# Batched product of attention weights and values over 96 heads

A Trainium2 kernel in Tile, and a series of changes to it. Each change is traced through the code, then its result is given.

The kernel treats the 96 heads as 24 groups of four and runs two units per group, each loaded by Pool DMAs that cast the attention weights to bf16 in `abf`. PE transposes pairs of bf16 values as fp32 words through `ident`, and DVE and ACT copy the results from four PSUM banks into `at`. Once per group, matmuls with `spread` redistribute v from `vr` over all partitions into `vbf`, and eight matmuls per product accumulate in two further banks. DVE and ACT copy each product into `ot`, PE transposes it back one unit later, and ACT (with DVE for half of the last unit) writes it into `osb`, a ring of ten group slots that Pool and SP store to `out`. Inside one critical section the order between engines is written by hand, mostly with semaphore counts.

## The reference

~~~python
import numpy as np
def setup_inputs():
    batch, n_heads, seq, head_dim = 8, 12, 1024, 64
    return {
        "attn_weights": np.random.randn(batch, n_heads, seq, seq).astype(np.float32),
        "v": np.random.randn(batch, n_heads, seq, head_dim).astype(np.float32),
    }
def reference(attn_weights: np.ndarray, v: np.ndarray) -> np.ndarray:
    return np.einsum('bhqs,bhsd->bhqd', attn_weights, v).astype(np.float32)
import numpy as _np_drawn
_drawn = setup_inputs
def setup_inputs():
    _np_drawn.random.seed(5946337)
    return _drawn()
~~~

## The kernel

This version passes the check below.

~~~python
from contextlib import ExitStack
import concourse.bass as bass
import concourse.tile as tile
from concourse import bass_utils, mybir
from concourse.bass import ds, ts
from concourse._compat import with_exitstack
@with_exitstack
def kernel_body(
    ctx: ExitStack,
    tc: tile.TileContext,
    attn_weights: bass.AP,
    v: bass.AP,
    out: bass.AP,
):
    nc = tc.nc
    fp32 = mybir.dt.float32
    bf16 = mybir.dt.bfloat16
    PE, DVE, ACT = (getattr(mybir.EngineType, x) for x in ("PE", "DVE", "Activation"))
    B, H, Q, S = attn_weights.shape
    D = v.shape[-1]
    NH = B * H
    P = 128
    VH = 4
    VP = P // VH
    G = Q // VP // 2
    GH = G // 2
    HP = P // 2
    KW = S // (2 * P)
    SB = S // P
    VB = S // VP // SB
    NV = NH // VH
    NU = 2 * NV
    HELD_FROM = NV - 8
    BY_SYNC = NV - 4
    NO = 8 + 2
    V_SLOT = 4
    HALVED = NU - 2
    TOGETHER = 8
    BURSTS = {8: ((0, 8),), 16: ((8, 2), (10, 6))}
    def slot(q):
        return q % NO
    attn_q = attn_weights.rearrange("b (hq four) (p r) s -> (b hq) (four p) (r s)", four=VH, p=VP)
    out_q = out.rearrange("b (hq four) (p r) d -> (b hq) (four p) (r d)", four=VH, p=VP)
    out_h = out.rearrange("b h q d -> (b h) q d")
    def out_n(q, fours):
        return out_h[ds(q * VH, fours * VH)].rearrange(
            "(n four) (p r) d -> (four p) n (r d)", four=VH, p=VP
        )
    v_2 = v.rearrange("b h q d -> (b h) q d").rearrange(
        "(hq two four) (p r) d -> hq (four p) two (r d)", two=2, four=VH, p=VP
    )
    def on_dve(g):
        return g % 8 in (0, 2, 4, 5, 7)
    def count_of(g):
        return sum(on_dve(x) == on_dve(g) for x in range(g + 1))
    PER_DVE = sum(on_dve(g) for g in range(G))
    PER_ACT = G - PER_DVE
    sem = tc.alloc_semaphore
    sb = lambda name, shape, dt: nc.alloc_sbuf_tensor(name, shape, dt).ap()
    ident = sb("ident", [P, P], fp32)
    spread = sb("spread", [P, VB, P], bf16)
    abf = [sb(f"abf{i}", [P, G, S], bf16) for i in range(2)]
    at = sb("at", [P, G, KW, P, 2], bf16)
    vr = sb("vr", [P, 2, VB, SB * D], bf16)
    vbf = sb("vbf", [P, SB, VH, D], bf16)
    ot = sb("ot", [P, GH, P], fp32)
    osb = sb("osb", [P, NO, 2 * G, D], fp32)
    v32 = osb[:, ds(V_SLOT, 2)].rearrange("p n r d -> p n (r d)")
    bank = [nc.alloc_psum_tensor(f"bank{i}", [P, 512], fp32).ap() for i in range(8)]
    pt = [b.rearrange("p (k j) -> p k j", k=KW) for b in bank[:4]]
    po = bank[4:6]
    px = bank[6:8]
    s_abf = [sem(f"s_abf{i}") for i in range(2)]
    s_second = {n: sem(f"s_second{n}") for n in range(HALVED, NU)}
    s_v0, s_v = sem("s_v0"), sem("s_v")
    s_osb = sem("s_osb")
    s_held, s_end = sem("s_held"), sem("s_end")
    s_t = {True: sem("s_t_dve"), False: sem("s_t_act")}
    s_sp, s_m = sem("s_sp"), sem("s_m")
    s_back = sem("s_back")
    s_cp = [sem(f"s_cp{g}") for g in range(G - 4)]
    s_last, s_ot, s_vbf = sem("s_last"), sem("s_ot"), sem("s_vbf")
    s_out, s_fin = sem("s_out"), sem("s_fin")
    s_const, s_vr = sem("s_const"), sem("s_vr")
    s_half, s_free = sem("s_half"), sem("s_free")
    nc.sync.dma_start(out=v32[:, 0], in_=v_2[0][:, 0])
    with tc.tile_critical(sync_engine=mybir.EngineType.Pool, no_gpsimd_drain=True):
        pe = nc.tensor
        def transpose_g(a, g, n):
            if g >= 4:
                pe.wait_ge(s_cp[g - 4], n)
            words = a[:, g].bitcast(fp32).rearrange("p (c k) -> p k c", k=KW)
            for k in range(KW):
                last = pe.matmul(
                    out=pt[g % 4][:, k],
                    lhsT=words[:, k],
                    rhs=ident,
                    is_transpose=True,
                    start=(k == 0),
                    stop=(k == KW - 1),
                )
            last.then_inc(s_t[on_dve(g)])
        def spread_v(two, banks):
            for h, ps in enumerate(banks):
                rows = ds(h * VP, VP)
                for b in range(VB):
                    last = pe.matmul(
                        out=ps,
                        lhsT=spread[rows, b],
                        rhs=vr[rows, two, b],
                        start=(b == 0),
                        stop=(b == VB - 1),
                    )
                last.then_inc(s_sp)
        def transpose_back(parts=((0, 4, px[0]), (4, 4, px[1]))):
            for j0, jn, ps in parts:
                for j in range(jn):
                    last = pe.matmul(
                        out=ps[:, ds(j * P, P)],
                        lhsT=ot[:, j0 + j],
                        rhs=ident,
                        is_transpose=True,
                        start=(j == 0),
                        stop=(j == jn - 1),
                    )
                last.then_inc(s_back)
        def multiply(outs, h, half):
            n = 0
            for kw in range(KW):
                for par in range(2):
                    last = pe.matmul(
                        out=outs,
                        lhsT=vbf[:, 2 * kw + par, h],
                        rhs=at[:, ds(half * GH, GH), kw, ds(h * VP, VP), par],
                        start=(n == 0),
                        stop=(n == SB - 1),
                    )
                    n += 1
            return last
        def pe_unit(i, n, both, loaded, it):
            pe.wait_ge(*loaded)
            for g in range(G):
                if g == GH:
                    pe.wait_ge(s_half, n)
                transpose_g(abf[i], g, n)
            pe.wait_ge(s_ot, both)
            if i == 0:
                pe.wait_ge(s_vr, it)
                odd = pe.snap((it - 1) % 2)
                with pe.If(odd > 0):
                    spread_v(1, po + px)
                with pe.Else():
                    spread_v(0, po + px)
                pe.wait_ge(s_vbf, it * 4)
            transpose_back()
            pe.wait_ge(s_last, both)
            for hp in range(2):
                for h in range(2):
                    for half in range(2):
                        outs = po[hp][ds(half * D, D), ds(h * GH * VP, GH * VP)]
                        last = multiply(outs, 2 * hp + h, half)
                last.then_inc(s_m)
        pe.wait_ge(s_const, 3 + VH)
        with nc.Fori(1, NV + 1, 1, engines=(PE,)) as it:
            loaded = pe.snap(it * 16)
            second = pe.snap(it * 2)
            first = pe.snap(second - 1)
            both = pe.snap(it * 4)
            pe_unit(0, first, pe.snap(both - 2), (s_abf[0], loaded), it)
            pe_unit(1, second, both, (s_abf[1], loaded), it)
        pe.wait_ge(s_ot, 2 * (NU + 1))
        transpose_back()
        def engine(dve):
            eng = nc.vector if dve else nc.scalar
            copy = nc.vector.tensor_copy if dve else nc.scalar.copy
            per = PER_DVE if dve else PER_ACT
            e = 0 if dve else 1
            def spread_copy(h, ps, count):
                eng.wait_ge(s_sp, count)
                copy(
                    out=vbf[:, :, h], in_=ps.rearrange("p (k d) -> p k d", k=SB)
                ).then_inc(s_vbf)
            def back_copy(rows, j0, jn, ps, count):
                eng.wait_ge(s_back, count)
                return copy(
                    out=rows.rearrange("p (half j) d -> p j half d", half=2)[:, ds(j0, jn)],
                    in_=ps[:, ds(0, jn * P)].rearrange("p (j half d) -> p j half d", half=2, d=D),
                )
            def rows_of(n):
                return osb[:, slot(n // 2), ds(n % 2 * G, G)]
            def back_copies(rows, count, free=None):
                if free is not None:
                    eng.wait_ge(s_free, free)
                for k in range(2):
                    last = back_copy(rows, 4 * k, 4, px[k], count + k + 1)
                last.then_inc(s_out)
            def copy_g(g, count):
                eng.wait_ge(s_t[dve], count)
                ins = copy(
                    out=at[:, g].rearrange("c k j two -> c (k j two)"),
                    in_=bank[g % 4].bitcast(bf16),
                )
                if g < G - 4:
                    ins.then_inc(s_cp[g])
                elif g == (G - 1 if dve else G - 2):
                    ins.then_inc(s_last)
            def product(count):
                eng.wait_ge(s_m, count)
                copy(
                    out=ot.rearrange("c j (h p) -> c h j p", h=VH)[:, ds(2 * e, 2)],
                    in_=po[e].rearrange("c (h j p) -> c h j p", h=2, j=GH),
                ).then_inc(s_ot)
            mine = [g for g in range(G) if on_dve(g) == dve]
            def unit(n, base, rows, free):
                of_t, of_sp, of_back, of_m = base
                for g in mine:
                    copy_g(g, of_t + (n * per + count_of(g)))
                if n % 2 == 0:
                    spread_copy(e, po[e], of_sp + (2 * n + e + 1))
                    spread_copy(2 + e, px[e], of_sp + (2 * n + e + 3))
                if not dve:
                    back_copies(rows, of_back + 2 * n, free)
                product(of_m + (2 * n + e + 1))
            un = 4
            with nc.Fori(1, NU // un + 1, 1, engines=(DVE if dve else ACT,)) as it:
                base = [eng.snap(it * (un * k) - un * k) for k in (per, 2, 2, 2)]
                if dve:
                    for n in range(un):
                        unit(n, base, None, None)
                else:
                    first = eng.snap((it * 2 - 2) % NO)
                    second = eng.snap((it * 2 - 1) % NO)
                    before = eng.snap((it * 2 + (NO - 3)) % NO)
                    free = eng.snap(it + 0)
                    for n, q in enumerate((before, first, first, second)):
                        rows = osb[:, ds(q, 1), ds((n - 1) % 2 * G, G)].rearrange(
                            "p one r d -> p (one r) d"
                        )
                        unit(n, base, rows, free if n == 1 else None)
            k = 1 - e
            back_copy(rows_of(NU - 1), 4 * k, 4, px[k], 2 * NU + k + 1).then_inc(s_fin)
        nc.vector.memset(ident, 0.0).then_inc(s_const)
        nc.vector.memset(spread, 0.0).then_inc(s_const)
        for h in range(2):
            nc.vector.memset(ot[:, :, ds(h * HP, HP)], 0.0).then_inc(s_ot)
        for half in range(2):
            last = nc.vector.tensor_copy(
                out=vr[:, 0, ds(half * (VB // 2), VB // 2)].rearrange("p b x -> p (b x)"),
                in_=v32[:, 0, ds(half * (SB * D * VB // 2), SB * D * VB // 2)],
            )
        last.then_inc(s_vr)
        engine(True)
        engine(False)
        nc.scalar.wait_ge(s_held, 16 * (BY_SYNC - HELD_FROM) // 2)
        pool = nc.gpsimd
        def load_attn(n):
            pieces = [(0, G)] if n < HALVED else [(0, GH), (GH, GH)]
            for g0, gn in pieces:
                pool.dma_start(
                    out=abf[n % 2][:, ds(g0, gn)].rearrange("p g s -> p (g s)"),
                    in_=attn_q[n // 2][:, ds((n % 2 * G + g0) * S, gn * S)],
                ).then_inc(s_abf[n % 2] if g0 == 0 else s_second[n], 16)
        def load_v(iv):
            pool.dma_start(
                out=vr.rearrange("p two b x -> p two (b x)"), in_=v_2[iv]
            ).then_inc(s_v, 16)
        def store(q, fours, eng, done):
            eng.wait_ge(s_out, 2 * (q + fours) + 1)
            at_slot = osb[:, ds(slot(q), fours)].rearrange("p n r d -> p n (r d)")
            eng.dma_start(
                out=out_n(q, fours), in_=at_slot,
                **({"single_packet": True} if eng is pool and fours == 2 else {}),
            ).then_inc(done, 16)
        def store_2(q):
            store(q, 2, pool, s_held)
        load_attn(0)
        load_attn(1)
        tc.wait_critical_data_deps()
        pool.wait_ge(s_const, 2)
        pool.affine_select(
            out=ident,
            in_=ident,
            compare_op=mybir.AluOpType.not_equal,
            fill=1.0,
            base=0,
            pattern=[[-1, P]],
            channel_multiplier=1,
        ).then_inc(s_const)
        for h in range(VH):
            pool.wait_ge(s_const, h + 3)
            pool.affine_select(
                out=spread[ds(h * VP, VP)],
                in_=spread[ds(h * VP, VP)],
                compare_op=mybir.AluOpType.not_equal,
                fill=1.0,
                base=0,
                pattern=[[1, VB], [-1, P]],
                channel_multiplier=VB,
            ).then_inc(s_const)
        for n in range(NU - 2):
            q, i = n // 2, n % 2
            if i == 0 and q % 2 == 1 and q + 1 < NV:
                pool.wait_ge(s_sp, 4 * (q + 1))
                load_v((q + 1) // 2)
            pool.wait_ge(s_t[True], (n + 1) * PER_DVE)
            load_attn(n + 2)
            if n == 0:
                pool.wait_ge(s_v0, 16)
                pool.tensor_copy(
                    out=vr[:, 1].rearrange("p b x -> p (b x)"), in_=v32[:, 1]
                ).then_inc(s_vr)
            if i == 0 and q % TOGETHER == 0 and 0 < q <= HELD_FROM:
                for q0, fours in BURSTS[q]:
                    store(q0, fours, pool, s_osb)
        for q in range(HELD_FROM, BY_SYNC, 2):
            store_2(q)
        pool.drain()
        nc.sync.dma_start(out=v32[:, 1], in_=v_2[0][:, 1]).then_inc(s_v0, 16)
        nc.sync.sem_inc(s_free, NO // 2)
        nc.sync.sem_inc(s_half, HALVED)
        for k in range(1, NV // 2):
            nc.sync.wait_ge(s_v, 16 * k)
            nc.sync.sem_inc(s_vr, 2)
            stored = 2 * (k - 1)
            if stored % TOGETHER == 0 and 0 < stored <= HELD_FROM:
                nc.sync.wait_ge(s_osb, 16 * sum(len(BURSTS[x]) for x in BURSTS if x <= stored))
                nc.sync.sem_inc(s_free, TOGETHER // 2)
        for n in range(HALVED, NU):
            nc.sync.wait_ge(s_second[n], 16)
            nc.sync.sem_inc(s_half)
        nc.sync.wait_ge(s_osb, 16 * sum(len(x) for x in BURSTS.values()))
        store(NV - 4, 2, nc.sync, s_end)
        store(NV - 2, 1, nc.sync, s_end)
        nc.sync.wait_ge(s_fin, 2)
        nc.sync.wait_ge(s_out, NU)
        nc.sync.dma_start(
            out=out_q[NV - 1], in_=osb[:, slot(NV - 1)].rearrange("p r d -> p (r d)")
        ).then_inc(s_end, 16)
        landed = nc.scalar.alloc_register("landed")
        nc.scalar.reg_mov(landed, 16 * 3)
    tc.keep_in_program_order(nc.scalar.wait_ge(s_end, nc.scalar.snap(landed)))
    tc.keep_in_program_order(nc.scalar.sem_inc(s_end, 1))
_INS = ['attn_weights', 'v']
_OUTS = [((8, 12, 1024, 64), 'float32')]
def kernel(**inputs):
    import numpy as _np
    import concourse.bacc as _bacc
    import concourse.tile as _tile
    from concourse import mybir as _mybir
    from concourse.bass_utils import run_bass_kernel_spmd as _run
    nc = _bacc.Bacc("TRN2", target_bir_lowering=False, num_devices=1)
    arrays, args = {}, []
    for name in _INS:
        a = _np.ascontiguousarray(inputs[name])
        if a.dtype.kind in "iu":
            a = a.astype(_np.int64)
        arrays[f"in_{name}_dram"] = a
        args.append(nc.dram_tensor(f"in_{name}_dram", a.shape, _mybir.dt.from_np(a.dtype), kind="ExternalInput").ap())
    for i, (shape, dtype) in enumerate(_OUTS):
        dt = _mybir.dt.from_np(_np.dtype(dtype))
        args.append(nc.dram_tensor(f"out_{i}_dram", shape, dt, kind="ExternalOutput").ap())
    with _tile.TileContext(nc) as tc:
        kernel_body(tc, *args)
    r = _run(nc, [arrays], core_ids=[0])
    got = tuple(r.results[0][f"out_{i}_dram"] for i in range(len(_OUTS)))
    return got[0]
~~~

## The check

Each version is built for the chip and then run in the instruction-level simulator with its race detector on. The run must end, and the outputs must be finite and agree with the reference within bounds. A version can fail by a data race (a PSUM bank conflict among them), a semaphore race, a deadlock, NaN or inf, wrong values, a read of memory that it has not written, or a refusal by the build. The simulator fills memory that was never written with NaN and refuses most reads of bytes that still belong to an earlier tile. Tile gives a tile its slot at its first write; tiles of one tag take their slots in the order in which the code first writes them, while other ready work may be reordered; a deadlock over slots is found when the kernel is built.

## Change 1, to the kernel above

~~~diff
--- before.py
+++ after.py
@@ -337,7 +337,7 @@
             out=out_q[NV - 1], in_=osb[:, slot(NV - 1)].rearrange("p r d -> p (r d)")
         ).then_inc(s_end, 16)
         landed = nc.scalar.alloc_register("landed")
-        nc.scalar.reg_mov(landed, 16 * 3)
+        nc.scalar.reg_mov(landed, 16 * 5)
     tc.keep_in_program_order(nc.scalar.wait_ge(s_end, nc.scalar.snap(landed)))
     tc.keep_in_program_order(nc.scalar.sem_inc(s_end, 1))
 _INS = ['attn_weights', 'v']
~~~

The change raises the value moved into the scalar register `landed`, which the closing `wait_ge` on `s_end` uses, from 48 to 80. Two things are to be checked: whether the DMAs that increment `s_end` bring it to the value in `landed`, and whether the waits on `s_held` and `s_end` together cover every store that no other wait covers.

Three DMAs carry `s_end`, all on SP: `store(NV - 4, 2, nc.sync, s_end)` for groups 20 and 21, `store(NV - 2, 1, nc.sync, s_end)` for group 22, and the last `dma_start` into `out_q[NV - 1]` for group 23. Each adds 16, so they bring it to 48. The only other increment is `nc.scalar.sem_inc(s_end, 1)`, kept in program order behind the wait on the same engine. The wait now asks for 80.

The other stores have their own waits. SP waits for `s_osb` at 48, three burst stores, groups 0 to 15. ACT waits for `s_held` at 32, two stores, groups 16 to 19. All 24 groups are covered, and no DMA is left to supply the missing 32.

ACT therefore stands at its wait with `s_end` at 48, and the one increment still to come is its own, behind that wait. SP, Pool, PE and DVE finish their work and stop at the barrier that closes the program, which needs ACT. ACT never arrives, so the circle is closed: a deadlock.

Verdict: it deadlocks.

Result: the version deadlocked.

~~~text
DeadlockException: Deadlock detected!
simulate(): machine quiescent with 5 timeline(s) still parked — deadlock:
  Core 0: ACT waits for an instruction of its own.
  The program has branches, so an instruction said to be still to come may never run.
  Core 0: ACT is stuck at I-984 (EventSemaphore): s_end (Sem108) is 48 and must be >= 80. ACT I-984 (EventSemaphore) would add 1, but ACT is stuck at it.
  Core 0: SP is stuck at I-1086 (EventSemaphore): barrier_Pool_Activation_PE_DVE_SP_release (Sem97) is 0 and must be >= 1. PL I-1089 (EventSemaphore, just before kernel.py:362) would add 4, but comes 1 instruction after I-1088, where PL is stuck; 1 more instruction would add to it.
[cut]
~~~

## Change 2, to the kernel above

~~~diff
--- before.py
+++ after.py
@@ -34,6 +34,8 @@
     BY_SYNC = NV - 4
     NO = 8 + 2
     V_SLOT = 4
+    V_AT_ONCE = 4
+    V_LOADS = {2: 2, **{q: V_AT_ONCE for q in range(V_AT_ONCE, NV, V_AT_ONCE)}}
     HALVED = NU - 2
     TOGETHER = 8
     BURSTS = {8: ((0, 8),), 16: ((8, 2), (10, 6))}
@@ -46,9 +48,11 @@
         return out_h[ds(q * VH, fours * VH)].rearrange(
             "(n four) (p r) d -> (four p) n (r d)", four=VH, p=VP
         )
-    v_2 = v.rearrange("b h q d -> (b h) q d").rearrange(
-        "(hq two four) (p r) d -> hq (four p) two (r d)", two=2, four=VH, p=VP
-    )
+    v_h = v.rearrange("b h q d -> (b h) q d")
+    def v_n(q, fours):
+        return v_h[ds(q * VH, fours * VH)].rearrange(
+            "(n four) (p r) d -> (four p) n (r d)", four=VH, p=VP
+        )
     def on_dve(g):
         return g % 8 in (0, 2, 4, 5, 7)
     def count_of(g):
@@ -61,7 +65,7 @@
     spread = sb("spread", [P, VB, P], bf16)
     abf = [sb(f"abf{i}", [P, G, S], bf16) for i in range(2)]
     at = sb("at", [P, G, KW, P, 2], bf16)
-    vr = sb("vr", [P, 2, VB, SB * D], bf16)
+    vr = sb("vr", [P, V_AT_ONCE, VB, SB * D], bf16)
     vbf = sb("vbf", [P, SB, VH, D], bf16)
     ot = sb("ot", [P, GH, P], fp32)
     osb = sb("osb", [P, NO, 2 * G, D], fp32)
@@ -83,7 +87,7 @@
     s_out, s_fin = sem("s_out"), sem("s_fin")
     s_const, s_vr = sem("s_const"), sem("s_vr")
     s_half, s_free = sem("s_half"), sem("s_free")
-    nc.sync.dma_start(out=v32[:, 0], in_=v_2[0][:, 0])
+    nc.sync.dma_start(out=v32[:, 0], in_=v_n(0, 1)[:, 0])
     with tc.tile_critical(sync_engine=mybir.EngineType.Pool, no_gpsimd_drain=True):
         pe = nc.tensor
         def transpose_g(a, g, n):
@@ -100,14 +104,14 @@
                     stop=(k == KW - 1),
                 )
             last.then_inc(s_t[on_dve(g)])
-        def spread_v(two, banks):
+        def spread_v(n, banks):
             for h, ps in enumerate(banks):
                 rows = ds(h * VP, VP)
                 for b in range(VB):
                     last = pe.matmul(
                         out=ps,
                         lhsT=spread[rows, b],
-                        rhs=vr[rows, two, b],
+                        rhs=vr[rows, n, b],
                         start=(b == 0),
                         stop=(b == VB - 1),
                     )
@@ -146,11 +150,17 @@
             pe.wait_ge(s_ot, both)
             if i == 0:
                 pe.wait_ge(s_vr, it)
-                odd = pe.snap((it - 1) % 2)
-                with pe.If(odd > 0):
-                    spread_v(1, po + px)
+                which = pe.snap((it - 1) % V_AT_ONCE)
+                with pe.If(which > 1):
+                    with pe.If(which > 2):
+                        spread_v(3, po + px)
+                    with pe.Else():
+                        spread_v(2, po + px)
                 with pe.Else():
-                    spread_v(0, po + px)
+                    with pe.If(which > 0):
+                        spread_v(1, po + px)
+                    with pe.Else():
+                        spread_v(0, po + px)
                 pe.wait_ge(s_vbf, it * 4)
             transpose_back()
             pe.wait_ge(s_last, both)
@@ -260,9 +270,10 @@
                     out=abf[n % 2][:, ds(g0, gn)].rearrange("p g s -> p (g s)"),
                     in_=attn_q[n // 2][:, ds((n % 2 * G + g0) * S, gn * S)],
                 ).then_inc(s_abf[n % 2] if g0 == 0 else s_second[n], 16)
-        def load_v(iv):
+        def load_v(q, fours):
             pool.dma_start(
-                out=vr.rearrange("p two b x -> p two (b x)"), in_=v_2[iv]
+                out=vr[:, ds(q % V_AT_ONCE, fours)].rearrange("p n b x -> p n (b x)"),
+                in_=v_n(q, fours),
             ).then_inc(s_v, 16)
         def store(q, fours, eng, done):
             eng.wait_ge(s_out, 2 * (q + fours) + 1)
@@ -276,12 +287,13 @@
         load_attn(0)
         load_attn(1)
         tc.wait_critical_data_deps()
+        one = pool.snap(pool.to_reg(1.0))
         pool.wait_ge(s_const, 2)
         pool.affine_select(
             out=ident,
             in_=ident,
             compare_op=mybir.AluOpType.not_equal,
-            fill=1.0,
+            fill=one,
             base=0,
             pattern=[[-1, P]],
             channel_multiplier=1,
@@ -299,9 +311,9 @@
             ).then_inc(s_const)
         for n in range(NU - 2):
             q, i = n // 2, n % 2
-            if i == 0 and q % 2 == 1 and q + 1 < NV:
+            if i == 0 and q + 1 in V_LOADS:
                 pool.wait_ge(s_sp, 4 * (q + 1))
-                load_v((q + 1) // 2)
+                load_v(q + 1, V_LOADS[q + 1])
             pool.wait_ge(s_t[True], (n + 1) * PER_DVE)
             load_attn(n + 2)
             if n == 0:
@@ -315,12 +327,13 @@
         for q in range(HELD_FROM, BY_SYNC, 2):
             store_2(q)
         pool.drain()
-        nc.sync.dma_start(out=v32[:, 1], in_=v_2[0][:, 1]).then_inc(s_v0, 16)
+        nc.sync.dma_start(out=v32[:, 1], in_=v_n(1, 1)[:, 0]).then_inc(s_v0, 16)
         nc.sync.sem_inc(s_free, NO // 2)
         nc.sync.sem_inc(s_half, HALVED)
         for k in range(1, NV // 2):
-            nc.sync.wait_ge(s_v, 16 * k)
-            nc.sync.sem_inc(s_vr, 2)
+            if 2 * k in V_LOADS:
+                nc.sync.wait_ge(s_v, 16 * (1 + list(V_LOADS).index(2 * k)))
+                nc.sync.sem_inc(s_vr, V_LOADS[2 * k])
             stored = 2 * (k - 1)
             if stored % TOGETHER == 0 and 0 < stored <= HELD_FROM:
                 nc.sync.wait_ge(s_osb, 16 * sum(len(BURSTS[x]) for x in BURSTS if x <= stored))
~~~

The change widens `vr` to four head groups, loads v under `V_LOADS`, selects the slot with nested `pe.If`, and passes `ident`'s fill as register `one`. Two things are to be checked: whether each `load_v` overwrites only `vr` slots whose `spread_v` reads the `s_sp` wait covers, and whether `s_vr` reaches `it` only after the slot `which` selects has been filled.

`V_LOADS` is 2 for group 2 and 4 for groups 4, 8, 12, 16 and 20. Group 2's load fills slots 2 and 3, which no earlier `spread_v` reads. The load for group q+1 waits for `s_sp` at 4(q+1), and each `spread_v` adds 4. At q = 3 the wait is 16, so groups 0 to 3 have been read before slots 0 to 3 are overwritten; at q = 7 it is 32, groups 0 to 7, and so on to q = 19.

`s_vr` starts with DVE's 1 for slot 0 and Pool's 1 for slot 1. Pool's copy follows ten DVE-bound transposes; g = 4 among them needs `s_cp[0]`, which DVE raises after its `vr` copies, so slot 0 is counted first. SP then waits for `s_v` at 16, 32, 48, 64, 80, 96 and adds 2, 4, 4, 4, 4, 4, ending at 24. Only one v load is in flight, since the next needs a spread of the group before it. `which` is (it-1) % 4, the slot that holds group it-1.

The register `one` is set before its select and written nowhere else.

Verdict: it passes the check.

Result: the version passed the check.

## Change 3, to the kernel above

~~~diff
--- before.py
+++ after.py
@@ -251,7 +251,6 @@
         last.then_inc(s_vr)
         engine(True)
         engine(False)
-        nc.scalar.wait_ge(s_held, 16 * (BY_SYNC - HELD_FROM) // 2)
         pool = nc.gpsimd
         def load_attn(n):
             pieces = [(0, G)] if n < HALVED else [(0, GH), (GH, GH)]
~~~

The change removes the scalar engine's wait on `s_held`, the semaphore that the two Pool stores issued by `store_2` increment. Two things are to be checked: whether something else makes the kernel's end wait until those stores have landed in `out`, and whether the `osb` slots they read stay unwritten until the reads are done.

The two stores are `store_2(16)` and `store_2(18)`, writing groups 16 to 19 of `out`. Each adds 16 to `s_held`, whose last value is 32. The removed line was the only wait on `s_held`. SP's wait for `s_osb` at 48 covers the three bursts, groups 0 to 15, and the closing wait for `s_end` at 48 covers groups 20 to 23. `pool.drain()` follows the two stores but names no semaphore. The full count on a DMA's completion semaphore is the sign that its data has landed, and no `wait_ge` asks for that count here.

The `osb` side is in order. Groups 16 and 17 lie in slots 6 and 7, groups 18 and 19 in slots 8 and 9, since `slot(q)` is q % 10. The groups after them, 20 to 23, go to slots 0 to 3, so the bytes under the two stores are not rewritten.

What is missing is a wait before the end of the program: no `wait_ge` covers the stores of four groups of `out`, and the build refuses a program whose output stores are not waited for.

Verdict: the build refuses it.

Result: the version was refused by the build.

~~~text
stores: the program may end before its outputs are written: each DMA to an output signals a semaphore, and the program waits for its last value: ['out_0_dram']
~~~
